# A change to a kernel

A Trainium2 kernel in raw Bass. Each change is traced through the code before it is run; then its result is given, and at the end why.

## The inputs

From the reference program:

~~~python
D_MODEL = 1024
BATCH = 1
SEQ = 256
DEPTH = 2
N_A_LAYERS = DEPTH // 2
N_B_LAYERS = DEPTH - N_A_LAYERS
N_DENSE_LAYERS = (DEPTH + 1) // 2
N_MOE_LAYERS = DEPTH // 2
N_META = 16
RG_BLOCK_WIDTH = 128
D_RNN = (4 * D_MODEL // 3) // RG_BLOCK_WIDTH * RG_BLOCK_WIDTH
N_RG_BLOCKS = D_RNN // RG_BLOCK_WIDTH
CONV_WIDTH = 4
RG_C = 8.0
N_HEADS = D_MODEL // 64
QK_NOPE = 64
QK_ROPE = 32
V_HEAD = 64
KV_LORA = D_MODEL // 4
Q_LORA = 3 * D_MODEL // 8
ROPE_THETA = 10000.0
Q_BLOCK = 128
D_FF = 3 * D_MODEL
N_EXPERTS = 8
TOP_K = 2
E_FF = 7 * D_MODEL // 2
RMS_EPS = 1e-6
kernel_name = "yoco_rglru_mla_moe_hybrid"
~~~

The reference program's inputs, by name, type and shape:

~~~text
x: float32 [1, 256, 1024]
meta_tokens: float32 [16, 1024]
a_pre_norm: float32 [1, 1024]
a_w_in: float32 [1, 1024, 2560]
a_conv_w: float32 [1, 4, 1280]
a_conv_b: float32 [1, 1280]
a_gate_a_w: float32 [1, 10, 128, 128]
a_gate_a_b: float32 [1, 1280]
a_gate_x_w: float32 [1, 10, 128, 128]
a_gate_x_b: float32 [1, 1280]
a_lambda: float32 [1, 1280]
a_w_out: float32 [1, 1280, 1024]
a_post_norm: float32 [1, 1024]
kv_norm: float32 [1024]
kv_w_dkv: float32 [1024, 288]
kv_latent_norm: float32 [256]
kv_w_ukv: float32 [256, 2048]
b_pre_norm: float32 [1, 1024]
b_w_dq: float32 [1, 1024, 384]
b_q_norm: float32 [1, 384]
b_w_uq: float32 [1, 384, 1536]
b_w_o: float32 [1, 1024, 1024]
b_post_norm: float32 [1, 1024]
f_pre_norm: float32 [1, 1024]
f_w_gate_up: float32 [1, 1024, 6144]
f_w_down: float32 [1, 3072, 1024]
f_post_norm: float32 [1, 1024]
m_pre_norm: float32 [1, 1024]
m_router_w: float32 [1, 1024, 8]
m_router_b: float32 [1, 8]
m_w_gate_up: float32 [1, 8, 1024, 7168]
m_w_down: float32 [1, 8, 3584, 1024]
m_post_norm: float32 [1, 1024]
~~~

## The kernel

This version passes the check below. Parts that the changes do not touch are left out, as marked.

~~~python
from contextlib import ExitStack
import numpy as np
import concourse.bass as bass
from concourse import mybir
ALU = mybir.AluOpType
ACT = mybir.ActivationFunctionType
F32 = mybir.dt.float32
F32R = mybir.dt.float32r
I32 = mybir.dt.int32
AX_X = mybir.AxisListType.X
P = 128
D = 1024
KD = D // P
META, SEQ = 16, 256
T = META + SEQ
XB = [(0, 128), (128, 128), (256, 16)]
TB = [(META, 128), (META + 128, 128)]
NB = len(TB)
# ... lines 19 to 21 left out
ALL, REAL = slice(0, T), slice(META, T)
RNN = 1280
RB = RNN // P
HB = RB // 2
CONV = 4
# ... lines 27 to 32 left out
NE, TOPK = 8, 2
EF = 3584
NT = 512
UT = EF // NT
# ... lines 37 to 44 left out
for _name, _w in (("a_pre", KD), ("conv_w", CONV * RB), ("conv_b", RB), ("ga_b", RB), ("gx_b", RB), ("lam", RB),
                  ("a_post", KD), ("kv_norm", KD), ("latent", KL), ("b_pre", KD), ("q_norm", KQ), ("b_post", KD),
                  ("f_pre", KD), ("f_post", KD), ("m_pre", KD), ("eps", 1), ("router_w", KD * NE)):
# ... lines 48 to 52 left out
for _name, _w in (("ident", P), ("ones", P), ("tri", P), ("iota", P), ("valid", NB), ("expert", 3 * NE),
# ... lines 54 to 56 left out
NCONST = _n
def chunk_plan():
# ... lines 59 to 69 left out
    plan += [("b_out", j, KD * 256) for j in range(4)]
    return plan
PLAN = chunk_plan()
CH = {(name, j): n for n, (name, j, _) in enumerate(PLAN)}
NC0 = len(PLAN)
# ... lines 75 to 77 left out
def tile_plan():
# ... lines 79 to 89 left out
    for half in range(2):
        plan += [("kn", 4 * half + m, "A") for m in range(4)] + [("v", (b, half), "A") for b in range(3)]
# ... lines 92 to 101 left out
    plan += [("b_out", m, "A") for m in range(KD)]
    return plan
TILES = tile_plan()
TN = {(name, j): n for n, (name, j, _) in enumerate(TILES)}
EMPTIED = [sum(x[2] == TILES[n][2] for x in TILES[:n + 1]) for n in range(len(TILES))]
NORMS = [("a", KD), ("ao", KD), ("f", KD), ("fo", KD), ("b", KD), ("ckv", KL), ("cq", KQ), ("bo", KD)]
NORM = {name: i for i, (name, _) in enumerate(NORMS)}
PARTS = [("a", KD), ("f", KD), ("kv", KD), ("b", KD), ("ckv", KL), ("cq", KQ), ("o", KD)]
PART = {name: sum(k for _, k in PARTS[:i]) for i, (name, _) in enumerate(PARTS)}
NORMED = {name: n - KD for name, n in PART.items()}
WIDE = {"cq": REAL, "bo": REAL}
# ... lines 113 to 117 left out
ADDED = {"ao": KD - 2, "fo": 2 * (KD - 2), "bo": 3 * (KD - 2)}
RES = {"ao": 0, "fo": KD, "bo": 2 * KD}
# ... lines 120 to 144 left out
def yoco_kernel(nc, w, params, consts, gain_rows, x_tok, out):
    with ExitStack() as ctx:
        def sb(name, shape, dt=F32, stack=None):
            return (stack or ctx).enter_context(nc.sbuf_tensor(name, shape, dt))
        def sem(name):
            return ctx.enter_context(nc.semaphore(name))
# ... lines 151 to 154 left out
        con = sb("con", [P, NCONST])
# ... lines 156 to 159 left out
        banks = [ctx.enter_context(nc.psum_tensor(f"bank{i}", [P, 512], F32)) for i in range(8)]
        def pr(name, c=None):
            a, b = PARAM[name]
            return par[:, a:b] if c is None else par[:, a + c:a + c + 1]
        def cn(name):
            a, b = CONST[name]
            return con[:, a:b]
        ident, ones, eps = cn("ident"), cn("ones"), pr("eps")
# ... lines 168 to 173 left out
        mix = mix_sq[:, 0:KD, :]
        sq = mix_sq[:, KD:2 * KD, :]
# ... lines 176 to 210 left out
        s_sb = mix.rearrange("p k n -> p (k n)")[:, 0:3 * SW].rearrange("p (h n) -> p h n", h=3)
        blank = sq.rearrange("p k n -> p (k n)")[:, KD * T - D:]
        pT = sq.rearrange("p k n -> p (k n)")[:, 0:8 * P].rearrange("p (h n) -> p h n", h=2)
# ... lines 214 to 216 left out
        SC = [(0, META, META + P), (META + P + 16, 0, KX)]
        eh_hi = sb("eh_hi", [P, KE, P], F32R)
        h_tok = sb("h_tok", [P, NB, D])
        u_tok = sb("u_tok", [P, NB, D])
        eh_lo = sb("eh_lo", [P, KE, P], F32R)
        x_hi = sb("x_hi", [P, KD, P], F32R)
        x_lo = sb("x_lo", [P, KD, P], F32R)
        acc = sb("acc", [P, NB, D])
        picked = sb("picked", [P, 2 * NB, D])
        e_silu = sb("e_silu", [P, 2, NT])
        e_h = sb("e_h", [P, 2, NT])
# ... lines 228 to 243 left out
        in_const, in_par, in_rows, in_ident = sem("in_const"), sem("in_par"), sem("in_rows"), sem("in_ident")
# ... lines 245 to 265 left out
        h_summed, h_sum, u_done, h_tok_done = sem("h_summed"), sem("h_sum"), sem("u_done"), sem("h_tok_done")
# ... lines 267 to 272 left out
        x_hi_done, x_lo_done = sem("x_hi_done"), sem("x_lo_done")
# ... lines 274 to 292 left out
        def source(name, j):
            return {
# ... lines 295 to 306 left out
                "b_out": lambda: w_bo[:, :, 256 * j:256 * j + 256],
# ... lines 308 to 317 left out
        def up_part(c):
            if c < 24:
                return c // 8, c // 4 % 2, 2 * (c % 4), 2, 2 * NT
            return 3, (c - 24) // 2, 4 * (c % 2), 4, NT
# ... lines 322 to 325 left out
        def _(pe):
# ... lines 327 to 332 left out
            def bank_of(name, j):
# ... lines 334 to 338 left out
                return banks[n % BANKS]
# ... lines 340 to 347 left out
            def columns_tile(name, m, wc, c0, act, kn, width=P, *keys, need=None, ready=None, at=ALL):
                ps = bank_of(name, m)
                for k in range(kn):
# ... lines 351 to 354 left out
                    last = product(ps[0:width, at], [x[:, k, c0:c0 + width] for x in wc],
                                   [x[:, k, at] for x in act], k == 0, k == kn - 1)
                mark(last, ("tile", TN[(name, m)]), *keys)
            def sum_block(name, src, k):
                kn = NORMS[NORM[name]][1]
                ps = banks[6 + NORM[name] % 2]
                last = nc.tensor.matmul(ps[:, WIDE.get(name, ALL)], ones, src, start=(k == 0), stop=(k == kn - 1))
                if k == kn - 1:
                    mark(last, ("sum", name))
            def sum_added(name, at=ALL):
                pe.wait_ge(sq_added, ADDED[name])
                nc.tensor.matmul(banks[6 + NORM[name] % 2][:, at], ones, sq[:, 0, at], start=True, stop=False)
            def sum_taken(name):
                for k in range(KD):
                    pe.wait_ge(sq_ready, SQ[name] + k + 1)
                    sum_block(name, sq[:, k, :], k)
# ... lines 371 to 374 left out
            def turn_tokens(name, src, c):
                ps = bank_of(name, c)
                for b, (t0, n) in enumerate(XB):
                    last = nc.tensor.transpose(ps[:, t0:t0 + n], src[0:n, b, c * P:(c + 1) * P], ident[0:n, 0:n])
# ... lines 379 to 414 left out
            sum_emptied("ao", "a_out", KD - 1, sq[:, KD - 1, :])
# ... lines 416 to 440 left out
            sum_emptied("fo", "f_down", KD - 1, sq[:, KD - 1, :])
# ... lines 442 to 447 left out
            for m in range(KQ):
                columns_tile("cq", m, chunk("dq", m // 2), P * (m % 2), (ub_hi, ub_lo), KD, P,
                             *([("chunk", CH[("dq", m // 2)])] if m else []), need=None if m else "b", at=REAL)
                if m == 0:
                    for k in range(KL):
                        sum_emptied("ckv", "ckv", k, sq[:, k, :])
            for k in range(KQ):
                sum_emptied("cq", "cq", k, sq[:, KL + k, REAL])
            pe.wait_ge(act_lo, PART["ckv"] + KL)
            for half in range(2):
                wc = chunk("ukv", half)
                for m in range(4 * half, 4 * half + 4):
                    columns_tile("kn", m, wc, P * (m % 4), (ckv_hi, ckv_lo), KL, at=slice(0, KX))
# ... lines 461 to 466 left out
            def scores(h):
                ps = bank_of("s", h)
                for b in range(NB):
                    c, k0, kn = SC[b]
                    last = nc.tensor.matmul(ps[:, c:c + kn], qT[h // 4 % 2][:, h % 4, P * b:P * b + P], kT[:, h, k0:k0 + kn],
                                            start=True, stop=True)
                mark(last, ("tile", TN[("s", h)]))
            def turn_probs(h):
# ... lines 475 to 477 left out
                for i, c in enumerate((0, SC[1][0] + META, SC[1][0] + META + P + META, P)):
                    last = nc.tensor.transpose(ps[:, P * i:P * i + P], p[:, c:c + P], ident)
                mark(last, ("tile", TN[("pt", h)]))
            def weigh(h):
                ps = banks[6 + h // 2 % 2]
# ... lines 483 to 493 left out
            def queries(g):
                wc = chunk("uq", g)
                for i, (name, m) in enumerate((("qn", 2 * g), ("qn", 2 * g + 1), ("qro", g), ("qsw", g))):
                    columns_tile(name, m, wc, P * i, (cq_hi, cq_lo), KQ, P, *([("chunk", CH[("uq", g)])] if i == 3 else []),
                                 at=REAL)
# ... lines 499 to 511 left out
                    weigh(h - LAG - 1)
            for h in range(HEADS - LAG, HEADS):
                turn_probs(h)
                weigh(h - 1)
            weigh(HEADS - 1)
            for j in range(4):
                wc = chunk("b_out", j)
                for m in (2 * j, 2 * j + 1):
                    columns_tile("b_out", m, wc, P * (m % 2), u, KD, P, *([("chunk", CH[("b_out", j)])] if m % 2 else []),
# ... lines 521 to 527 stand in the diff
                pe.wait_ge(res_done, RES["bo"] + k + 1)
                for b, (t0, n) in enumerate(TB):
                    last = nc.tensor.transpose(banks[2 * b + k // 4][:, P * (k % 4):P * (k % 4) + P],
                                               hT[:, k, t0:t0 + n], ident)
                    if k % 4 == 3:
                        mark(last, ("h_tok", b, k // 4))
                for b, (t0, n) in enumerate(TB):
                    nc.tensor.matmul(banks[6][:, NE * b:NE * b + NE], hT[:, k, t0:t0 + n], gw[:, k, :],
# ... lines 536 to 556 stand in the diff
            def expert(it):
                def emark(ins, *keys):
                    mark(ins, *(("e",) + key for key in keys))
                def echunk(c):
                    pe.wait_ge(lo_done, it * EC + (NC0 + c + 1))
                    s = (NC0 + c) % SPLIT
                    k = up_part(c)[3] if c < 4 * UT else 2
                    return [x[s][:].rearrange("p (k n) -> p k n", k=k) for x in (w_hi, w_lo)]
                def turn_x(half):
                    for f in range(4):
                        c = NT * half + P * f
                        last = nc.tensor.transpose(banks[2 + half][:, P * f:P * f + P], x_rows[:, c:c + P], ident)
                    return last
                def turn(u):
# ... lines 571 to 574 left out
                    for j in js:
                        for f in range(4):
                            last = nc.tensor.transpose(banks[6 + j % 2][:, P * f:P * f + P],
                                                       e_h[:, j % 2, bass.ds(f, P, step=4)], ident)
                    emark(last, ("turned", u))
                def bank_ready(c):
                    if c == 8:
                        pe.wait_ge(y_done, it * 2 + 2)
                    if c == 12:
                        pe.wait_ge(silu_done, it * UT + 2)
                    if c == 16:
                        pe.wait_ge(eh_done, it * UT + 2)
                    if c == 20:
                        pe.wait_ge(silu_done, it * UT + 4)
                    if c == 24:
# ... lines 590 to 601 stand in the diff
                                           [x[:, k, NT * i:NT * i + NT] for x in wc], k0 + k == 0, k0 + k == KD - 1)
                    emark(last, ("chunk", c))
                    if c in TURNS:
                        turn(TURNS.index(c))
                for d in range(KE // 2):
                    wc = echunk(4 * UT + d)
                    bank_ready(4 * UT + d)
                    if d == 6:
                        pe.wait_ge(x_landed, it * 16 + 16)
# ... lines 611 to 615 left out
                    for n in range(2):
                        for f in range(2):
                            ff = 2 * d + f
                            last = product(banks[4 + n][:, :], (eh_hi[:, ff, :], eh_lo[:, ff, :]),
                                           [x[:, f, NT * n:NT * n + NT] for x in wc], ff == 0, ff == KE - 1)
                    emark(last, ("chunk", 4 * UT + d))
                    if 4 * UT + d in TURNS:
                        turn(TURNS.index(4 * UT + d))
            with pe.Fori(0, rounds) as r:
                with pe.Fori(0, NE) as e:
                    expert(r * NE + e)
            step["per_expert"] = count[0] - base
            last_it = rounds * NE
            pe.wait_ge(sel_end_done, 1)
            for b in range(NB):
# ... lines 631 to 637 stand in the diff
                    mark(nc.tensor.matmul(banks[2 * n + b][:, :], selT[:, b, :], y_exp[:, NT * n:NT * n + NT],
                                          start=True, stop=True), ("last_scattered", 2 * n + b))
        def at(eng, *key):
            eng.wait_ge(pe_done, step[key if len(key) > 1 else key[0]])
        def at_tile(eng, name, j):
            at(eng, "tile", TN[(name, j)])
            return banks[TN[(name, j)] % BANKS]
        def at_expert(eng, it, *key):
# ... lines 646 to 648 left out
        def slot_free(eng, n):
            if n >= SPLIT:
                at(eng, "chunk", n - SPLIT)
# ... lines 652 to 657 left out
        def _(sp):
            sp.dma_start(par[:], params).then_inc(in_par, 16)
            for b, (t0, n) in enumerate(XB):
                sp.dma_start(x_in[0:n, b, :], x_tok[t0:t0 + n, :]).then_inc(in_x[b], 16)
            sp.dma_start(con[:, 0:2 * P], consts[:, 0:2 * P]).then_inc(in_ident, 16)
            for n, (name, j, cols) in enumerate(PLAN):
                if n == RAW:
                    sp.dma_start(con[:, 2 * P:], consts[:, 2 * P:]).then_inc(in_const, 16)
                if n >= RAW:
                    sp.wait_ge(lo_done, n - RAW + 1)
                src = source(name, j)
                sp.dma_start(raw[n % RAW][:, 0:cols].rearrange("p (k n) -> p k n", k=src.shape[1]), src)\
                    .then_inc(landed[n % RAW], 16)
            def expert_loads(it, e, chunks=EC):
                up = w["m_w_gate_up"][0, bass.ds(e, 1)].rearrange("a (k p) n -> p (a k) n", p=P)
                dn = w["m_w_down"][0, bass.ds(e, 1)].rearrange("a (j p i) n -> p (a j) (i n)", p=P, i=4)
                for c in range(chunks):
                    slot = (NC0 + c) % RAW
                    if c == 8:
# ... lines 677 to 683 stand in the diff
                    if c < 4 * UT:
                        u, g, k0, kn, w_cols = up_part(c)
                        src = up[:, k0:k0 + kn, EF * g + 2 * NT * u:EF * g + 2 * NT * u + w_cols]
                    else:
                        d = c - 4 * UT
                        src = dn[:, d // 2:d // 2 + 1, 2 * D * (d % 2):2 * D * (d % 2) + 2 * D]
                    sp.dma_start(raw[slot][:].rearrange("p (k n) -> p k n", k=src.shape[1]), src)\
                        .then_inc(landed[slot], 16)
            with sp.Fori(0, NE) as e:
                expert_loads(e, e)
            sp.wait_ge(rounds_ready, 1)
            rounds = sp.value_load(rounds_i[0:1, 0:1], min_val=1, max_val=NB)
            with sp.If(rounds > 1):
                with sp.Fori(1, rounds) as r:
                    with sp.Fori(0, NE) as e:
                        expert_loads(r * NE + e, e)
            expert_loads(rounds * NE, 0, 2)
            for b in range(NB):
                sp.wait_ge(fin_done, b + 1)
                sp.dma_start(out[P * b:P * b + P, :], h_tok[:, b, :]).then_inc(out_written, 16)
            sp.wait_ge(out_written, 16 * NB)
        @block.gpsimd
        def _(pool):
# ... lines 707 to 713 left out
            link(nc.gpsimd.tensor_scalar(lt[0], pr("lam"), -1.0, 0.0, ALU.mult, ALU.max))
            link(nc.gpsimd.tensor_scalar(lt[1], lt[0], 2.0, None, ALU.mult))
            nc.gpsimd.tensor_tensor(lt[1], lt[1], pr("lam"), ALU.add).then_inc(lam_abs, 1)
# ... lines 717 to 729 left out
            def add_squares(name, tile, at=ALL):
                for m in range(1, KD - 1):
# ... lines 732 to 734 left out
                    nc.gpsimd.tensor_tensor(sq[:, 0, at], sq[:, 0, at], sq[:, m, at], ALU.add).then_inc(sq_added, 1)
# ... lines 736 to 752 left out
            for half in range(2):
                pool.wait_ge(krope_copied, half + 1)
                pool.wait_ge(emptied["A"], EMPTIED[TN[("kn", 4 * half + 3)]])
# ... lines 756 to 764 left out
            add_squares("bo", "b_out", REAL)
            pool.wait_ge(res_done, RES["bo"] + 1)
            pool.dma_start(grow[:], gain_rows[0:1, 0:D].to_broadcast([P, D])).then_inc(in_rows, 16)
            pool.dma_start(rbias[:], gain_rows[0:1, D:D + NE].to_broadcast([P, NE])).then_inc(in_rows, 16)
# ... lines 769 to 773 left out
            pool.wait_ge(u_done, 2 * NB)
# ... lines 775 to 799 left out
        def _(act):
            issued = [0]
            def ahead(n):
                while issued[0] <= min(n, NC0 - 1):
                    c = issued[0]
                    name, j, cols = PLAN[c]
                    act.wait_ge(landed[c % RAW], 16 * (c // RAW + 1))
                    slot_free(act, c)
                    src, dst = raw[c % RAW][:, 0:cols], w_hi[c % SPLIT]
                    dst = dst[:, 0:cols] if name not in ("dkr", "uq") else dst[:, :]
                    for d, s in pieces(name, source(name, j).shape[1], src, dst):
                        last = nc.scalar.copy(d, s)
                    last.then_inc(hi_done, 1)
                    issued[0] += 1
            def empty(name, j, dst, func=ACT.Copy, rows=None, **kw):
# ... lines 815 to 817 left out
            def empty_squared(name, m, dst, square, at=ALL):
                ps = at_tile(act, name, m)
                nc.scalar.activation(dst, ps[:, at], ACT.Copy)
                nc.scalar.activation(square, ps[:, at], ACT.Square).then_inc(emptied["A"], 1)
            def squares(after, n, at=ALL):
                for k in range(KD):
                    act.wait_ge(after, n + k + 1)
                    nc.scalar.activation(sq[:, k, at], hT[:, k, at], ACT.Square).then_inc(sq_ready, 1)
            def root(name):
                i, kn = NORM[name], NORMS[NORM[name]][1]
                at(act, "sum", name)
                c = WIDE.get(name, ALL)
                nc.scalar.activation(rstd[:, i % 2, c], banks[6 + i % 2][:, c], ACT.Sqrt, bias=eps,
                                     scale=1.0 / (kn * P)).then_inc(root_taken, 1)
            def rounded(name, dst, src, kn, at=ALL):
                for k in range(kn):
# ... lines 834 to 849 left out
            nc.scalar.activation(x_rs, x_ss, ACT.Sqrt, bias=eps, scale=1.0 / D).then_inc(root_taken, 1)
            act.wait_ge(x_root, 1)
            nc.scalar.activation(x_norm[:, 1, :], x_in[:, 1, :], ACT.Copy, scale=x_rs[:, 1:2]).then_inc(x_scaled[1], 1)
            ahead(0)
            for c in range(KD):
                ps = at_tile(act, "uT", c)
                nc.scalar.activation(u_hi[:, c, :], ps[:, 0:T], ACT.Copy, scale=pr("a_pre", c)).then_inc(act_hi, 1)
            ahead(2)
            act.wait_ge(lam_abs, 1)
            nc.scalar.activation(lt[2], lt[1], ACT.Exp, scale=-1.0).then_inc(lam_exp, 1)
            def take_xr(j):
                for m in (2 * j, 2 * j + 1):
                    ps = at_tile(act, "xr", m)
                    nc.scalar.activation(xc[:, m, :], ps[:, 0:T], ACT.Identity, bias=pr("conv_b", m),
                                         scale=pr("conv_w", RB * (CONV - 1) + m))
# ... lines 865 to 872 left out
            def take_gates(half):
                act.wait_ge(c8_done, 1)
                for m in range(half * HB, half * HB + HB):
                    empty("r", m, r_la[:, m, :], ACT.Sigmoid, bias=pr("ga_b", m))
                    empty("i", m, ig[:, m, :], ACT.Sigmoid, bias=pr("gx_b", m))
            def decay(half):
# ... lines 879 to 881 left out
                for m in range(half * HB, half * HB + HB):
                    nc.scalar.activation(th[:, m % HB, :], r_la[:, m, :], ACT.Tanh, scale=c8[:, m:m + 1])
                for m in range(half * HB, half * HB + HB):
                    last = nc.scalar.activation(r_la[:, m, :], r_la[:, m, :], ACT.Exp, scale=c8[:, m:m + 1])
                last.then_inc(a_ready, 1)
            def roots(half):
                act.wait_ge(root_in, half + 1)
                nc.scalar.activation(th, th, ACT.Sqrt, scale=-1.0).then_inc(root_done, 1)
# ... lines 890 to 928 left out
            for m in range(KD):
                ahead(CH[("a_out", m)] + 2)
                empty_squared("a_out", m, mix[:, m, :], sq[:, m, :])
# ... lines 932 to 934 left out
            rounded("f", u_hi, sq, KD)
# ... lines 936 to 952 left out
            for q in range(KD // 2):
                for r in range(3):
                    ahead(CH[("f_down", 3 * q + r)] + 2)
                for m in (2 * q, 2 * q + 1):
                    empty_squared("f_down", m, mix[:, m, :], sq[:, m, :])
# ... lines 958 to 960 left out
            rounded("kv", u_hi, sq, KD)
            rounded("b", ub_hi, mix, KD, REAL)
            ahead(CH[("dkv", 0)] + 2)
            for m in range(KL):
                empty_squared("ckv", m, ckv[:, m, :], sq[:, m, :])
            ahead(CH[("dkr", 0)] + 2)
            for m in range(KQ):
                ahead(CH[("dq", m // 2)] + 2)
                empty_squared("cq", m, cq[:, m, REAL], sq[:, KL + m, REAL], REAL)
# ... lines 970 to 974 left out
            rounded("cq", cq_hi, cq, KQ, REAL)
            for half in range(2):
                ahead(CH[("ukv", half)] + 2)
                for m in range(4 * half, 4 * half + 4):
                    ps = at_tile(act, "kn", m)
# ... lines 980 to 991 left out
            def take_queries(g):
                ahead(CH[("uq", g)])
                for m in (2 * g, 2 * g + 1):
                    ps = at_tile(act, "qn", m)
                    i = 2 * (m % 2)
                    nc.scalar.copy(qT[g % 2][0:NOPE, i, :], ps[0:NOPE, REAL])
                    nc.scalar.copy(qT[g % 2][0:NOPE, i + 1, :], ps[NOPE:P, REAL]).then_inc(emptied["A"], 1)
            take_queries(0)
            ahead(CH[("uq", 1)])
            for h in range(HEADS + LAG + 2):
                if h < HEADS:
                    act.wait_ge(emptied["V"], EMPTIED[TN[("s", h)]])
                    for b in range(NB):
                        c, _, kn = SC[b]
                        i = 3 * (h % 3) + b
                        last = nc.scalar.activation(s_sb[:, h % 3, c:c + kn], s_sb[:, h % 3, c:c + kn], ACT.Exp,
                                                    bias=nbias[:, i:i + 1], scale=-1.0, accum_out=rsum[:, i:i + 1])
# ... lines 1009 to 1014 left out
                    t = h - LAG
                    ps = at_tile(act, "pt", t)
                    if t >= 2:
                        at(act, "weighed", t - 2)
                    nc.scalar.copy(pT[:, t % 2, :], ps[:, :]).then_inc(emptied["A"], 1)
                if LAG + 1 < h <= HEADS + LAG and h % 2 == LAG % 2:
                    k = (h - LAG - 2) // 2
                    at(act, "weighed", 2 * k + 1)
# ... lines 1023 to 1040 stand in the diff
                    i = 2 * b + half
                    nc.scalar.activation(acc[:, b, NT * half:NT * half + NT], banks[i][:, :], ACT.Square, accum_out=halves[:, i:i + 1])\
                        .then_inc(h_summed, 1)
            act.wait_ge(h_sum, 1)
            nc.scalar.activation(mrs, mss, ACT.Sqrt, bias=eps, scale=1.0 / D).then_inc(rstd_t, 1)
            act.wait_ge(mrs_done, 1)
            for b in range(NB):
                for half in range(2):
                    nc.scalar.activation(u_tok[:, b, NT * half:NT * half + NT], banks[2 * b + half][:, :], ACT.Copy,
                                         scale=mrs[:, b:b + 1]).then_inc(u_done, 1)
            prime(ACT.Exp)
# ... lines 1052 to 1068 stand in the diff
                for c in range(EC):
                    split(it, c + 2, lambda: slot_free_in_loop(act, it, c + 2))
                    if c in SILUS:
                        u = SILUS.index(c)
                        at_expert(act, it, "chunk", c - 1)
                        if u:
                            act.wait_ge(eh_done, it * UT + 2 * u)
                        for i, j in enumerate(up_tiles(u)):
                            nc.scalar.activation(e_silu[:, i, :], banks[UP_BANKS[u][0][i]][:, :], ACT.Silu)\
                                .then_inc(silu_done, 1)
                    if c - 1 in TURNS:
                        u = TURNS.index(c - 1)
                        at_expert(act, it, "turned", u)
                        for j in up_tiles(u):
                            nc.scalar.copy(eh_hi[:, 4 * j:4 * j + 4, :],
# ... lines 1084 to 1090 stand in the diff
                    nc.scalar.copy(y_exp[:, NT * n:NT * n + NT], banks[4 + n][:, :]).then_inc(y_done, 1)
            with act.Fori(0, rounds) as r:
                with act.Fori(0, NE) as e:
                    expert(r * NE + e)
            prime(ACT.Sqrt)
            for i in range(2 * NB):
                act.wait_ge(added, i + 1)
                n, b = i // NB, i % NB
                nc.scalar.activation(picked[:, NB + b, NT * n:NT * n + NT], acc[:, b, NT * n:NT * n + NT], ACT.Square,
                                     accum_out=halves[:, 2 * b + n:2 * b + n + 1]).then_inc(fin_sum, 1)
            act.wait_ge(fin_std, 1)
            nc.scalar.activation(mrs, mss, ACT.Sqrt, bias=eps, scale=1.0 / D).then_inc(fin_std, 1)
        @block.vector
        def _(dve):
# ... lines 1105 to 1110 left out
            def ahead(n):
                while issued[0] <= min(n, NC0 - 1):
                    c = issued[0]
                    name, j, cols = PLAN[c]
                    dve.wait_ge(hi_done, c + 1)
                    k = source(name, j).shape[1]
                    full = name in ("dkr", "uq")
                    src, hi, lo = raw[c % RAW][:, 0:cols], w_hi[c % SPLIT][:], w_lo[c % SPLIT][:]
                    if not full:
                        hi, lo = hi[:, 0:cols], lo[:, 0:cols]
                    for (d, s), (h, _) in zip(pieces(name, k, src, lo), pieces(name, k, src, hi.bitcast(F32))):
                        last = nc.vector.tensor_tensor(d, s, h, ALU.subtract)
                    last.then_inc(lo_done, 1)
                    issued[0] += 1
# ... lines 1125 to 1130 left out
            def scaled_at(dst, src, gain, k, r, at):
                return nc.vector.scalar_tensor_tensor(out=dst[:, k, at], in0=src[:, k, at], scalar=pr(gain, k),
                                                      in1=r[:, at], op0=ALU.mult, op1=ALU.mult)
            def normalise(parts, r):
                blocks = [(p, k) for p in parts for k in range(p[6])]
                for i in range(len(blocks) + 2):
                    if i < len(blocks):
                        (name, lo, hi, dst, src, gain, _, at), k = blocks[i]
                        scaled_at(dst, src, gain, k, r, at).then_inc(norm_f32, 1)
                    if i >= 2:
                        (name, lo, hi, dst, src, gain, _, at), k = blocks[i - 2]
                        dve.wait_ge(act_hi, PART[name] + k + 1)
                        nc.vector.tensor_tensor(lo[:, k, at], dst[:, k, at], hi[:, k, at].bitcast(F32),
                                                ALU.subtract).then_inc(act_lo, 1)
            def residual(name, gain):
                c = WIDE.get(name, ALL)
                r = reciprocal_of_root(name)
                for k in range(KD + 1):
                    if k < KD:
                        scaled_at(mix, mix, gain, k, r, c).then_inc(res_scaled, 1)
                    if k:
                        dve.wait_ge(res_scaled, RES[name] + k)
                        nc.vector.tensor_tensor(hT[:, k - 1, c], hT[:, k - 1, c], mix[:, k - 1, c], ALU.add)\
                            .then_inc(res_done, 1)
                dve.wait_ge(res_done, RES[name] + KD)
# ... lines 1156 to 1170 left out
            for c in range(KD):
                ps = at_tile(dve, "uT", c)
                dve.wait_ge(act_hi, c + 1)
                nc.vector.scalar_tensor_tensor(out=u_lo[:, c, :], in0=ps[:, 0:T], scalar=pr("a_pre", c),
                                               in1=u_hi[:, c, :].bitcast(F32), op0=ALU.mult, op1=ALU.subtract)                    .then_inc(act_lo, 1)
# ... lines 1176 to 1182 left out
            def conv(m):
                dve.wait_ge(emptied["A"], EMPTIED[TN[("xr", m)]])
                for k in range(CONV - 1):
                    ins = nc.vector.scalar_tensor_tensor(out=xc[:, m, :], in0=xr_gy[:, m, k:k + T],
                                                         scalar=pr("conv_w", RB * k + m), in1=xc[:, m, :],
# ... lines 1188 to 1191 left out
            def conv_low(m):
                dve.wait_ge(xc_hi_done, m + 1)
                nc.vector.tensor_tensor(xc_lo[:, m, :], xc[:, m, :], xc_hi[:, m, :].bitcast(F32), ALU.subtract)\
# ... lines 1195 to 1247 left out
            for m in range(RB):
                dve.wait_ge(z_hi, m + 1)
                nc.vector.tensor_tensor(xc_lo[:, m, :], xc[:, m, :], xc_hi[:, m, :].bitcast(F32), ALU.subtract)\
# ... lines 1251 to 1253 left out
            residual("ao", "a_post")
            normalise([("f", u_lo, u_hi, sq, hT, "f_pre", KD, ALL)], reciprocal_of_root("f"))
            def f_low(m):
                dve.wait_ge(fhi_done, m + 1)
                nc.vector.tensor_tensor(hid_lo[:, m, :], f_h[:, m % 4, :], hid_hi[:, m, :].bitcast(F32), ALU.subtract)\
# ... lines 1259 to 1277 left out
            residual("fo", "f_post")
            normalise([("kv", u_lo, u_hi, sq, hT, "kv_norm", KD, ALL), ("b", ub_lo, ub_hi, mix, hT, "b_pre", KD, REAL)],
# ... lines 1280 to 1293 left out
            normalise([("cq", cq_lo, cq_hi, cq, cq, "q_norm", KQ, REAL)], reciprocal_of_root("cq"))
# ... lines 1295 to 1297 left out
            nc.vector.tensor_tensor(gw[:], pr("router_w").rearrange("p (k e) -> p k e", k=KD),
                                    pr("m_pre")[:, :, None].to_broadcast([P, KD, NE]), ALU.mult)
# ... lines 1300 to 1304 left out
            def rotate_queries(g):
                ahead(CH[("uq", g)])
                ps = at_tile(dve, "qro", g)
                nc.vector.tensor_tensor(rope_a[:, REAL], ps[:, REAL], cn("cos")[:, REAL], ALU.mult)\
                    .then_inc(emptied["V"], 1)
                ps = at_tile(dve, "qsw", g)
                nc.vector.tensor_tensor(rope_b[:, REAL], ps[:, REAL], cn("sin")[:, REAL], ALU.mult)\
                    .then_inc(emptied["V"], 1)
                dve.wait_ge(emptied["V"], EMPTIED[TN[("qsw", g)]])
                link(nc.vector.tensor_tensor(rope_a[:, REAL], rope_a[:, REAL], rope_b[:, REAL], ALU.add))
                for i in range(4):
                    last = nc.vector.tensor_copy(qT[g % 2][NOPE:QK, i, :], rope_a[ROPE * i:ROPE * i + ROPE, REAL])
# ... lines 1317 to 1319 left out
            for h in range(HEADS + LAG + 3):
                if h < HEADS:
# ... lines 1322 to 1325 left out
                    for b in range(NB):
                        c, _, kn = SC[b]
                        last = nc.vector.tensor_tensor_reduce(s_sb[:, h % 3, c:c + kn], ps[:, c:c + kn], s_mask[:, c:c + kn],
# ... lines 1329 to 1333 left out
                if 1 <= h < HEADS + 1:
# ... lines 1335 to 1338 left out
                    for b in range(NB):
                        c, _, kn = SC[b]
                        last = nc.vector.tensor_scalar(s_sb[:, t % 3, c:c + kn], s_sb[:, t % 3, c:c + kn],
                                                       rcp[:, i + b:i + b + 1], None, ALU.mult)
                    last.then_inc(prob_done, 1)
                if h % 4 == 3:
                    ahead(CH[("uq", 0)] + h // 4 + 2)
                if LAG + 2 < h <= HEADS + LAG + 1 and h % 2 == (LAG + 1) % 2:
                    k = (h - LAG - 3) // 2
                    dve.wait_ge(act_hi, PART["o"] + k + 1)
                    nc.vector.tensor_tensor(u_lo[:, k, REAL], banks[6 + k % 2][:, 0:SEQ],
# ... lines 1350 to 1356 stand in the diff
                nc.vector.tensor_tensor(w_lo[s][:], raw[(NC0 + c) % RAW][:], w_hi[s][:].bitcast(F32), ALU.subtract)\
                    .then_inc(lo_done, 1)
            a_, lg, p_, o1, o2, pos, t_, v_ = (rt[:, k, :] for k in range(8))
            cols = rt[:, 9, :]
            m1, i1, m2, i2, s_, c_ = (cols[:, NB * k:NB * k + NB] for k in range(6))
            def v3(x):
                return x.rearrange("p (b e) -> p b e", b=NB)
            def wide(x):
# ... lines 1365 to 1377 stand in the diff
            nc.vector.reciprocal(mrs, mrs).then_inc(mrs_done, 1)
            dve.wait_ge(mrs_done, 1)
            at(dve, "logits")
            for b in range(NB):
                ins = nc.vector.scalar_tensor_tensor(out=v3(lg)[:, b, :], in0=banks[6][:, NE * b:NE * b + NE],
                                                     scalar=mrs[:, b:b + 1], in1=rbias[:], op0=ALU.mult, op1=ALU.add)
            link(ins)
            for m_, i_, o_, from_ in ((m1, i1, o1, lg), (m2, i2, o2, p_)):
# ... lines 1386 to 1392 left out
                link(nc.vector.tensor_tensor(v3(o_), v3(t_), wide(i_), ALU.is_equal))
                if o_ is o1:
                    link(nc.vector.scalar_tensor_tensor(out=p_, in0=o1, scalar=-1.0e30, in1=lg, op0=ALU.mult, op1=ALU.add))
            nc.vector.tensor_tensor(a_, o1, o2, ALU.add).then_inc(assigned, 1)
            nc.vector.tensor_tensor(gap, m2, m1, ALU.subtract).then_inc(logit_gap, 1)
            at(dve, "positions")
            link(nc.vector.tensor_copy(pos, banks[7][:, 0:NB * NE]))
            for b in range(NB):
# ... lines 1401 to 1406 stand in the diff
            for k, o_ in enumerate((o1, o2)):
                for b in range(NB):
                    i = NB * k + b
                    ins = nc.vector.tensor_tensor_reduce(v3((lg, p_)[k])[:, b, :], v3(o_)[:, b, :], v3(v_)[:, b, :], 1.0, 0.0,
                                                         ALU.mult, ALU.add, dest[:, i:i + 1])
            link(ins)
            nc.vector.tensor_copy(x_index[:], dest[:]).then_inc(index_done, 1)
            nc.vector.tensor_scalar(y_index[:], dest[:], float(P), None, ALU.add).then_inc(index_done, 1)
            at(dve, "totals")
            link(nc.vector.tensor_reduce(c_[:, 0:1], banks[6][:, 0:NE], AX_X, ALU.max))
# ... lines 1417 to 1421 left out
                ins = nc.vector.tensor_scalar(sel_end[:, b, :], cn("iota"), i1[:, b:b + 1], v3(a_)[:, b, NE - 1:NE],
                                              ALU.is_equal, ALU.mult)
            ins.then_inc(sel_end_done, 1)
            def form_gates():
                dve.wait_ge(gap_exp, 1)
                nc.vector.tensor_tensor(i2, v3(o2)[:, :, NE - 1], gap, ALU.mult)
                link(nc.vector.tensor_scalar(s_, gap, 1.0, None, ALU.add))
                nc.vector.tensor_tensor(i2, i2, v3(o1)[:, :, NE - 1], ALU.add)
# ... lines 1430 to 1443 stand in the diff
                for c in range(EC):
                    if c in MULTS:
                        u = MULTS.index(c)
                        js = up_tiles(u)
                        dve.wait_ge(silu_done, it * UT + (js[-1] + 1))
                        at_expert(dve, it, "chunk", c - 1)
                        if u:
                            at_expert(dve, it, "turned", u - 1)
                        for i, j in enumerate(js):
                            nc.vector.tensor_tensor(e_h[:, j % 2, :], banks[UP_BANKS[u][1][i]][:, :], e_silu[:, i, :],
                                                    ALU.mult).then_inc(eh_done, 1)
                    split(it, c + 2)
                    if c - 1 in TURNS:
                        for j in up_tiles(TURNS.index(c - 1)):
                            dve.wait_ge(eh_hi_done, it * UT + (j + 1))
                            nc.vector.tensor_tensor(eh_lo[:, 4 * j:4 * j + 4, :],
                                                    banks[6 + j % 2][:, :].rearrange("p (f n) -> p f n", f=4),
                                                    eh_hi[:, 4 * j:4 * j + 4, :].bitcast(F32), ALU.subtract)\
# ... lines 1462 to 1468 stand in the diff
            at_final(dve, rounds, "last_turned")
            nc.vector.tensor_copy(selT[:], banks[6][:, 0:NB * P].rearrange("p (b n) -> p b n", b=NB))\
                .then_inc(selT_done, 1)
            dve.wait_ge(acc_done, 3 * NB + 1)
            dve.wait_ge(gates_done, 1)
            for i in range(2 * NB):
                at_final(dve, rounds, "last_scattered", i)
                n, b = i // NB, i % NB
                y = acc[:, b, NT * n:NT * n + NT]
                nc.vector.scalar_tensor_tensor(out=y, in0=banks[i][:, :], scalar=m1[:, b:b + 1], in1=y,
# ... lines 1479 to 1486 left out
            for b in range(NB):
                nc.vector.scalar_tensor_tensor(out=h_tok[:, b, :], in0=picked[:, b, :], scalar=mrs[:, b:b + 1],
                                               in1=h_tok[:, b, :], op0=ALU.mult, op1=ALU.add).then_inc(fin_done, 1)
_WEIGHTS = ["a_w_in", "a_gate_a_w", "a_gate_x_w", "a_w_out", "kv_w_dkv", "kv_w_ukv", "b_w_dq", "b_w_uq", "b_w_o",
            "f_w_gate_up", "f_w_down", "m_w_gate_up", "m_w_down"]
_VECTORS = {"a_pre": "a_pre_norm", "conv_b": "a_conv_b", "ga_b": "a_gate_a_b", "gx_b": "a_gate_x_b",
            "lam": "a_lambda", "a_post": "a_post_norm", "kv_norm": "kv_norm", "latent": "kv_latent_norm",
            "b_pre": "b_pre_norm", "q_norm": "b_q_norm", "b_post": "b_post_norm", "f_pre": "f_pre_norm",
            "f_post": "f_post_norm", "m_pre": "m_pre_norm"}
def shape_constants():
# ... lines 1497 to 1499 left out
    put("ident", np.eye(P))
# ... lines 1501 to 1503 left out
    put("valid", [[float(i < n) for _, n in TB] for i in range(P)])
# ... lines 1505 to 1508 left out
    half = ROPE // 2
# ... lines 1510 to 1539 left out
~~~

## The check

Each version is built for the chip and then run in the instruction-level simulator with its race detector on. The run must end, and the outputs must be finite and agree with the reference within bounds. A version can fail by a data race, a semaphore race, a deadlock, NaN or inf, wrong values, a read of memory that it has not written, or a refusal by the build. The simulator fills memory that was never written with NaN and refuses most reads of bytes that still belong to an earlier tile.

## Change 1, to the kernel above

~~~diff
--- before.py
+++ after.py
@@ -521,7 +521,11 @@
                                  need=None if m else "o", at=REAL)
             sum_added("bo", REAL)
             sum_emptied("bo", "b_out", KD - 1, sq[:, KD - 1, REAL])
+            def keep_busy(n):
+                for _ in range(n):
+                    nc.tensor.matmul(banks[4][:, :], ident, con[:, 0:NT], start=True, stop=True)
             pe.wait_ge(gw_done, 1)
+            keep_busy(4)
             zeros = cn("mask1")[:, 0:NB * NE]
             nc.tensor.matmul(banks[6][:, 0:NB * NE], ones, zeros, start=True, stop=False)
             for k in range(KD):
@@ -536,21 +540,22 @@
                                      start=False, stop=False)
             last = nc.tensor.matmul(banks[6][:, 0:NB * NE], ones, zeros, start=False, stop=True)
             mark(last, "logits")
+            keep_busy(5)
             pe.wait_ge(assigned, 1)
             a = rt[:, 0, :]
             nc.tensor.matmul(banks[7][:, 0:NB * NE], cn("tri"), a, start=True, stop=False)
             mark(nc.tensor.matmul(banks[7][:, NE:NB * NE], ones, a[:, 0:NE], start=False, stop=True), "positions")
             nc.tensor.matmul(banks[6][:, 0:NE], ones, a[:, 0:NE], start=True, stop=False)
             mark(nc.tensor.matmul(banks[6][:, 0:NE], ones, a[:, NE:NB * NE], start=False, stop=True), "totals")
-            pe.wait_ge(h_tok_done, 2 * NB)
             pe.wait_ge(u_done, 2 * NB)
             pe.wait_ge(sel_done, 1)
             for k in range(KD):
                 for b in range(NB):
-                    last = nc.tensor.matmul(banks[2 + k // 4][:, P * (k % 4):P * (k % 4) + P],
+                    last = nc.tensor.matmul(banks[4 + k // 4][:, P * (k % 4):P * (k % 4) + P],
                                             u_tok[:, b, P * k:P * k + P], sel[:, b, :], start=(b == 0), stop=(b == NB - 1))
                 if k % 4 == 3:
                     mark(last, ("first_x", k // 4))
+            pe.wait_ge(h_tok_done, 2 * NB)
             pe.wait_ge(rounds_ready, 1)
             rounds = pe.value_load(rounds_i[0:1, 0:1], min_val=1, max_val=NB)
             base = step["loop"] = count[0]
@@ -590,12 +595,12 @@
                         pe.wait_ge(eh_done, it * UT + 4)
                     if c == 28:
                         pe.wait_ge(eh_done, it * UT + 6)
-                pe.wait_ge(x_hi_done, it + 1)
-                pe.wait_ge(x_lo_done, it + 1)
                 for c in range(4 * UT):
                     wc = echunk(c)
                     bank_ready(c)
                     u, g, k0, kn, w_cols = up_part(c)
+                    if c < 4:
+                        pe.wait_ge(x_lo_done, it * KD + (k0 + kn))
                     for i, bank in enumerate(UP_BANKS[u][g]):
                         for k in range(kn):
                             last = product(banks[bank][:, :], (x_hi[:, k0 + k, :], x_lo[:, k0 + k, :]),
@@ -631,7 +636,7 @@
                 last = nc.tensor.transpose(banks[6][:, P * b:P * b + P], sel_end[:, b, :], ident)
             mark(last, "last_turned")
             pe.wait_ge(selT_done, 1)
-            pe.wait_ge(x_lo_done, last_it + 1)
+            pe.wait_ge(x_lo_done, last_it * KD + KD)
             for n in range(2):
                 pe.wait_ge(y_done, last_it * 2 + (n + 1))
                 for b in range(NB):
@@ -677,7 +682,7 @@
                         sp.wait_ge(y_done, it * 2 + 2)
                         sp.dma_start(y_slots[bass.ds(it * P, P), :], y_exp[:]).then_inc(y_stored, 16)
                     if c == 16:
-                        sp.wait_ge(x_hi_done, it + 1)
+                        sp.wait_ge(x_hi_done, it * KD + KD)
                         sp.wait_ge(x_sent, 16 * 2 * NB)
                         sp.dma_start(x_rows[:], x_slots[bass.ds(it * P + P, P), :]).then_inc(x_landed, 16)
                     sp.wait_ge(lo_done, it * EC + (NC0 + c - RAW + 1))
@@ -1023,18 +1028,18 @@
                     nc.scalar.copy(u_hi[:, k, REAL], banks[6 + k % 2][:, 0:SEQ]).then_inc(act_hi, 1)
             prime(ACT.Sqrt)
             act.wait_ge(zeroed, ZEROED)
-            for j in range(4):
-                ahead(CH[("b_out", j)] + 2)
-                for m in (2 * j, 2 * j + 1):
-                    empty_squared("b_out", m, mix[:, m, REAL], sq[:, m, REAL], REAL)
             def split(it, c, free):
                 slot = (NC0 + c) % RAW
                 act.wait_ge(landed[slot], it * (16 * EC // RAW) + 16 * ((NC0 + c) // RAW + 1))
                 free()
                 nc.scalar.copy(w_hi[(NC0 + c) % SPLIT][:], raw[slot][:]).then_inc(hi_done, 1)
+            for j in range(4):
+                ahead(CH[("b_out", j)] + 2)
+                if j >= 2:
+                    split(0, j - 2, lambda: slot_free(act, NC0 + j - 2))
+                for m in (2 * j, 2 * j + 1):
+                    empty_squared("b_out", m, mix[:, m, REAL], sq[:, m, REAL], REAL)
             root("bo")
-            for c in range(2):
-                split(0, c, lambda: slot_free(act, NC0 + c))
             for half in range(2):
                 for b in range(NB):
                     at(act, "h_tok", b, half)
@@ -1052,17 +1057,13 @@
             act.wait_ge(logit_gap, 1)
             nc.scalar.activation(gap, gap, ACT.Exp).then_inc(gap_exp, 1)
             prime(ACT.Silu)
-            def take_x():
-                for k in range(KD):
-                    last = nc.scalar.activation(x_hi[:, k, :], banks[2 + k // 4][:, P * (k % 4):P * (k % 4) + P], ACT.Copy,
-                                                scale=pr("m_pre", k))
-                last.then_inc(x_hi_done, 1)
+            def take_x(bank, half):
+                for k in range(4 * half, 4 * half + 4):
+                    nc.scalar.activation(x_hi[:, k, :], bank[:, P * (k % 4):P * (k % 4) + P], ACT.Copy,
+                                         scale=pr("m_pre", k)).then_inc(x_hi_done, 1)
             for half in range(2):
                 at(act, "first_x", half)
-                for k in range(4 * half, 4 * half + 4):
-                    last = nc.scalar.activation(x_hi[:, k, :], banks[2 + half][:, P * (k % 4):P * (k % 4) + P], ACT.Copy,
-                                                scale=pr("m_pre", k))
-            last.then_inc(x_hi_done, 1)
+                take_x(banks[4 + half], half)
             act.wait_ge(rounds_ready, 1)
             rounds = act.value_load(rounds_i[0:1, 0:1], min_val=1, max_val=NB)
             def expert(it):
@@ -1084,7 +1085,8 @@
                                            banks[6 + j % 2][:, :].rearrange("p (f n) -> p f n", f=4)).then_inc(eh_hi_done, 1)
                     if c == 4 * UT + 10:
                         at_expert(act, it, "x")
-                        take_x()
+                        for half in range(2):
+                            take_x(banks[2 + half], half)
                 at_expert(act, it, "chunk", EC - 1)
                 act.wait_ge(y_stored, it * 16 + 16)
                 for n in range(2):
@@ -1350,7 +1352,6 @@
                                             u_hi[:, k, REAL].bitcast(F32), ALU.subtract).then_inc(act_lo, 1)
             for j in range(4):
                 ahead(CH[("b_out", j)] + 2)
-            residual("bo", "b_post")
             def split(it, c):
                 dve.wait_ge(hi_done, it * EC + (NC0 + c + 1))
                 s = (NC0 + c) % SPLIT
@@ -1365,13 +1366,8 @@
                 return x[:, :, None].to_broadcast([P, NB, NE])
             split(0, 0)
             split(0, 1)
-            for half in range(2):
-                for b in range(NB):
-                    dve.wait_ge(h_summed, NB * half + b + 1)
-                    nc.vector.tensor_copy(h_tok[:, b, 512 * half:512 * half + 512], banks[2 * b + half][:, :])\
-                        .then_inc(h_tok_done, 1)
-                if half == 0:
-                    dve.wait_ge(in_rows, 32)
+            residual("bo", "b_post")
+            dve.wait_ge(in_rows, 32)
             dve.wait_ge(h_summed, 2 * NB)
             nc.vector.tensor_reduce(mss, halves.rearrange("p (b h) -> p b h", h=2), AX_X, ALU.add).then_inc(h_sum, 1)
             dve.wait_ge(rstd_t, 1)
@@ -1401,6 +1397,11 @@
                 ins = nc.vector.tensor_scalar(sel[:, b, :], cn("iota"), v3(pos)[:, b, 0:1], v3(a_)[:, b, 0:1],
                                               ALU.is_equal, ALU.mult)
             ins.then_inc(sel_done, 1)
+            for half in range(2):
+                for b in range(NB):
+                    dve.wait_ge(u_done, 2 * b + half + 1)
+                    nc.vector.tensor_copy(h_tok[:, b, 512 * half:512 * half + 512], banks[2 * b + half][:, :])\
+                        .then_inc(h_tok_done, 1)
             nc.vector.tensor_scalar(t_, pos, float(P), float((NE - 1) * P), ALU.is_ge, ALU.mult)
             link(nc.vector.tensor_tensor(v_, pos, first, ALU.add))
             link(nc.vector.tensor_tensor(v_, v_, t_, ALU.add))
@@ -1430,14 +1431,13 @@
                 link(nc.vector.reciprocal(gate[:, 0:NB], s_))
                 nc.vector.tensor_tensor(m1, i2, gate[:, 0:NB], ALU.mult).then_inc(gates_done, 1)
             form_gates()
-            def take_x(n):
-                dve.wait_ge(x_hi_done, n)
+            def take_x(n, pair):
                 for k in range(KD):
-                    last = nc.vector.scalar_tensor_tensor(
-                        out=x_lo[:, k, :], in0=banks[2 + k // 4][:, P * (k % 4):P * (k % 4) + P], scalar=pr("m_pre", k),
-                        in1=x_hi[:, k, :].bitcast(F32), op0=ALU.mult, op1=ALU.subtract)
-                last.then_inc(x_lo_done, 1)
-            take_x(1)
+                    dve.wait_ge(x_hi_done, n * KD + (k + 1))
+                    nc.vector.scalar_tensor_tensor(
+                        out=x_lo[:, k, :], in0=pair[k // 4][:, P * (k % 4):P * (k % 4) + P], scalar=pr("m_pre", k),
+                        in1=x_hi[:, k, :].bitcast(F32), op0=ALU.mult, op1=ALU.subtract).then_inc(x_lo_done, 1)
+            take_x(0, banks[4:6])
             dve.wait_ge(rounds_ready, 1)
             rounds = dve.value_load(rounds_i[0:1, 0:1], min_val=1, max_val=NB)
             def expert(it):
@@ -1462,7 +1462,7 @@
                                 .then_inc(eh_lo_done, 1)
                     if c == 4 * UT + 10:
                         at_expert(dve, it, "x")
-                        take_x(it + 2)
+                        take_x(it + 1, banks[2:4])
             with dve.Fori(0, rounds) as r:
                 with dve.Fori(0, NE) as e:
                     expert(r * NE + e)
~~~

### Trace

1. Hunks in order.
- PE: adds `keep_busy`, matmuls `ident` x `con[:, 0:NT]` into `banks[4]`; 4 after `gw_done`, 5 after "logits".
- PE: `first_x` moves from banks 2/3 to banks 4/5; the `h_tok_done` wait moves below it.
- PE expert: entry waits on `x_hi_done`, `x_lo_done` go; for `c < 4` a wait `x_lo_done >= it*KD + k0 + kn`.
- PE tail: `x_lo_done >= last_it*KD + KD`.
- SP: `x_hi_done >= it*KD + KD`.
- ACT: `split(0, 0/1)` moves into the `b_out` loop at j = 2, 3.
- ACT: `take_x(bank, half)` increments per k; first from banks 4/5, in the loop from banks 2/3.
- DVE: `residual("bo")` moves after `split(0,0)`, `split(0,1)`; the `h_tok` copies move after `sel_done` and wait on `u_done`.
- DVE: `take_x(n, pair)` waits and increments per k.

2. `keep_busy` operands. fp32 `ident` [128,128], moving [128,512], output 512 fp32, one bank: legal. Does `con` have 512 columns? `ident, ones, tri, iota` alone give 4P = 512. Columns 256..511 arrive under `in_const`. PE already reads `cn("mask1")` on the next line and `cn("tri")` later. Its own wait is left out, but the `in_const` DMA is issued at `n == RAW`, and DVE reads `cos`/`sin` from that DMA before producing `qT`, which PE consumes in attention. The order holds transitively.

3. `keep_busy(4)` and the last reader of bank 4. Tiles use `banks[n % BANKS]`; norms and `weigh` use 6/7. BANKS is left out; `b_out` tiles m = 0..7 rotate through the low banks, so one of them can sit in bank 4. ACT reads it in `empty_squared` (Copy, then Square with `emptied["A"]`). PE has just issued `sum_emptied("bo", "b_out", KD - 1, ...)`, which reads `sq[:, 7]`, written by the last Square, and so must follow tile 7's emptying; its body is left out. `emptied["A"]` counts in ACT's FIFO order, so all earlier tiles are covered. No reader remains in bank 4.

4. `keep_busy(5)`. The `h_tok` transposes go to `banks[2*b + k//4]`, i.e. banks 0..3; logits go to bank 6. ACT and DVE in this phase read 0..3, 6, 7. Bank 4 has no reader until "first_x". `first_x` follows on PE; the Trainium skill, "TensorE: Matmul & The Clock Gate", states matmuls start and end in program order, so its `start=True` writes land after the filler.

5. `first_x` accumulation in bank 4: k = 0, b = 0 `start`, b = 1 `stop`; then k = 1 starts in columns 128..255. Groups run one after another, so no start clears an open group. All 512 columns are rewritten, leaving no filler data.

6. Bank conflict in `take_x`. ACT: for k = 0..3 it reads `banks[4][:, P*k : P*k+P]`, each with `.then_inc(x_hi_done, 1)`. DVE: `dve.wait_ge(x_hi_done, n*KD + (k+1))`, then reads `pair[k // 4]`. With n = 0, k = 0: DVE waits for value 1, which ACT's k = 0 instruction gives, then reads `banks[4][:, 0:128]`. ACT meanwhile runs k = 1, 2, 3 on `banks[4][:, 128:512]`, all 128 partitions, with no wait on DVE. Is anything else holding DVE back? Before it DVE waits on `u_done`, "totals", `gap_exp`, none of which follows ACT's k = 3. The old code waited `x_hi_done >= n`, given only after k = 7; that order is removed. The Trainium skill, "PSUM — Partial Sum Buffer", states that two engines on one bank and quadrant collide, read against read and at disjoint columns included. So DVE k = 0..2 is unordered with ACT k = 1..3 in bank 4, and k = 4..6 with ACT k = 5..7 in bank 5. The same repeats in banks 2/3 on every trip. This is an unordered pair of bank accesses.

7. Moved `h_tok` copies. ACT's `u_tok` copies run b outer, half inner: `u_done` = 1..4 for banks 0, 1, 2, 3, matching `2*b + half + 1`. DVE reaches them after "positions" and waits per bank; the earlier Square reads precede on ACT. Each copy follows ACT's last read of that bank. PE overwrites banks 0..3 only after `h_tok_done >= 4`, now before the expert loop. `mss` still waits `h_summed >= 4`. Closed.

8. Counts. After the first take both semaphores are 8; trip `it` raises them to (it+2)*8. `up_part(c)` for c = 0..3 gives k0 = 0, 2, 4, 6, kn = 2: waits 2, 4, 6, 8 at it = 0; at it = 7, 58..64; `x_lo_done` k+1 implies `x_hi_done` k+1. Tail with rounds = 1: last_it = 8, wait 72 = (7+2)*8, met. SP at it = 0 waits 8, same point as the old value 1. DVE `take_x(it+1)` at it = 0 waits 9..16. Each semaphore has one incrementing engine. No semaphore fault.

9. Banks 4/5 reuse after the first take. With the entry waits gone, PE's c = 0 matmuls wait only for `x_lo_done >= 2`, while ACT and DVE may still read banks 4/5 (trip 0) or 2/3 (later trips). `UP_BANKS` is left out. For c < 4, u = 0, g = 0; group g = 1 at c = 4 follows the wait for 8. `bank_ready(8)` waits `y_done`, tying banks 4/5 to c = 8; that suggests c = 0..3 use other banks, but the lines are not printed. Not decided.

10. Moved splits, deadlock question. ACT at j = 2: `split(0,0)` waits `landed` for chunk NC0 and `slot_free(NC0)`, PE chunk NC0 − SPLIT. `b_out` chunks are NC0−4..NC0−1. SP loads chunk NC0 after `lo_done >= NC0 − RAW + 1`, which DVE's `ahead` gives before any `bo` wait. With SPLIT = 3, j = 2 needs chunk `b_out` 1 (tiles 2, 3) and j = 3 needs `b_out` 2 (tiles 4, 5); PE can issue tile 5 once earlier banks are emptied, and ACT has emptied 0..5 by j = 3. With SPLIT = 2, j = 2 needs tiles 4, 5 with 0..3 emptied, also free. SPLIT and RAW are left out. `ahead(CH+2)` has issued NC0−1 by j = 1, so `hi_done` order holds. DVE's splits wait `hi_done` NC0+1, NC0+2, given before `root("bo")`; ACT needs nothing from `residual` there. No cycle appears.

11. `residual("bo")` moved: PE waits `res_done` per k, Pool waits `res_done` for `grow`; `in_rows >= 32` follows `residual`, which feeds Pool's wait. No cycle.

12. Weighing. Counts, splits, `h_tok` copies and the filler close. Step 9 is open on unseen lines. Step 6 stands on printed lines: ACT and DVE read one PSUM bank with nothing ordering them, on every schedule, first in bank 4 at the first `take_x`. Values would be right if the conflict went unflagged, so a pass remains possible; the forecast is a data race by bank conflict.

Verdict before the run: it fails with a data race (chance of passing: 36 in 100).

### Result

The version failed with a data race.

~~~text
PsumBankConflict: PSUM bank conflict (core 0): DVE READ(bank4) and the earlier Activation READ(bank4) both use PSUM bank 4, partitions 0-31, and nothing orders them: the earlier instruction is Activation instruction #488 and engine DVE is only synchronized with Activation instructions through #485.
Prior Instruction I-6743 : ACT Activation out=[dt.float32r@x_hi_set+384:[[1024, 128], [1, 128]]] in=[dt.float32@bank4_set+384:[[512, 128], [1, 128]], 0, dt.float32@par_set+144:[[214, 128], [1, 1]], 0] func=ActivationFunctionType.Copy  update:S[x_hi_done]++1
Current Instruction I-8052 : DVE TensorScalarPtr wait:S[x_hi_done]>=1 out=[dt.float32r@x_lo_set:[[1024, 128], [1, 128]]] in=[dt.float32@bank4_set:[[512, 128], [1, 128]], dt.float32@par_set+141:[[214, 128], [1, 1]], dt.float32@x_hi_set:[[1024, 128], [1, 128]]] op0=AluOpType.mult reverse0=False op1=AluOpType.subtract reverse1=False apply_transpose=False is_tensor_scalar_addr=False is_scalar_tensor_tensor=True is_tensor_tensor_scan=False negate_second_output=False  update:S[x_lo_done]++1
~~~

## Trying a fix

Step 6 found this. DVE's wait `x_hi_done>=1` synchronizes it through Activation #485, while #488 still reads `bank4` columns 384 on. Each DVE read must follow ACT's last read of that bank, so the wait must count 4 or 8 per take; the loop's banks 2/3 share this line.

~~~diff
--- before.py
+++ after.py
@@ -1434,5 +1434,5 @@
             def take_x(n, pair):
                 for k in range(KD):
-                    dve.wait_ge(x_hi_done, n * KD + (k + 1))
+                    dve.wait_ge(x_hi_done, n * KD + (4 * (k // 4) + 4))
                     nc.vector.scalar_tensor_tensor(
                         out=x_lo[:, k, :], in0=pair[k // 4][:, P * (k % 4):P * (k % 4) + P], scalar=pr("m_pre", k),
~~~

DVE starts on a bank only after ACT's fourth read there; the halves then overlap in different banks. The last wait stays `n * KD + 8`, which ACT reaches without DVE, so no new cycle appears. Open is step 9: PE's `c < 4` matmuls run while DVE may still read. The `bank_ready` waits make banks 0/1 likely for them, away from both pairs. A fault hidden later in the loop remains possible. Chance of passing: 86 in 100.

The patched version passed the check.

The run confirms that waits for 4 and 8 per take order the reads of banks 4/5 and 2/3; it was not run on a chip. The patch cures the fault. It gives up the overlap of the two engines within a bank and keeps it across the two halves. The forecast's banks 0/1 for `c < 4` is a guess at the left-out `UP_BANKS`. The try's sentence that each DVE read must follow ACT's last read of that bank is too strict: ACT could instead wait on `x_lo_done` before its next read of the same bank. That was not run.

## Why change 1 failed

The rule that decides is stated by the Trainium skill, "PSUM — Partial Sum Buffer": two engines may not use one PSUM bank and quadrant at once, read against read and at disjoint columns included. Before the change ACT incremented `x_hi_done` once per take, after k = 7, and DVE waited for that before its first read, so the two never read a bank together. On a chip such a collision raises `PSUM_COLLISION`, and colliding readers mostly get wrong data.

The trace in hindsight. Step 6 decided it. Step 12 is false for the chip in "Values would be right if the conflict went unflagged": the PSUM skill page says colliding readers mostly get wrong data. The counts of step 8 hold (2, 4, 6, 8; 58..64; 72; 9..16). Step 9 is false in "wait only for `x_lo_done >= 2`" and in its case of banks 2/3 on later trips: `echunk(0)` also waits for `lo_done >= it * EC + (NC0 + 1)`. For `it >= 1` DVE gives that count in `split(it - 1, EC)`, which it issues after its `take_x` of trip `it - 1` and which waits for an ACT copy issued after ACT's own take. For banks 4/5 on trip 0 the step's doubt holds, because `split(0, 0)` comes before the first take. Steps 2, 3, 9 and 10 rested on left-out lines (`in_const` waits, BANKS, `UP_BANKS`, SPLIT, RAW); step 9 stayed open for trip 0. The patched version differs from the failing one in DVE's `take_x` wait alone, so the check accepts those places there; for the chip they are not run.

To carry over. When a single completion wait between two engines that read the same PSUM banks is split into per-slice waits, check that every two accesses by different engines to one bank and quadrant are still ordered, in either direction, and not only the accesses to the same slice. Here one way is to let the second engine's first read of a bank wait for the first engine's last read of it.
